# A change to a kernel

A Trainium2 kernel in raw Bass. Each change is traced through the code before it is run; then its result is given, and at the end why.

## The inputs

From the reference program:

~~~python
D_MODEL = 1024
BATCH = 1
SEQ = 512
DEPTH = 1
CHUNK = 64
D_MIX = D_MODEL
D_SSM = D_MIX // 2
D_ATT = D_MIX - D_SSM
SSM_GROUP = 16
N_SSM_GROUPS = D_SSM // SSM_GROUP
SSM_STATE = 64
HEAD_DIM = 64
N_HEADS = D_ATT // HEAD_DIM
LEFT_CHUNKS = 8
BAND = (LEFT_CHUNKS + 1) * CHUNK
MAX_REL = 128
D_FF = -(-8 * D_MODEL // (3 * 256)) * 256
D_IN = D_SSM + 3 * D_ATT
EPS = 1e-6
DT_MIN = 1e-3
DT_MAX = 1e-1
DEPTH_2 = 4
N_MIXERS = 3
SB_HEAD_DIM = 128
SB_HEADS = D_MODEL // SB_HEAD_DIM
DIFF_HALF_DIM = 128
DIFF_HEADS = D_MODEL // (2 * DIFF_HALF_DIM)
MEM_HEAD_DIM = 64
MEM_HEADS = 4
MEM_LEN = 256
MEM_WIDTH = MEM_HEADS * MEM_HEAD_DIM
MIX_WIDTH = D_MODEL
IN_WIDTH = 3 * MIX_WIDTH + MEM_WIDTH
OUT_IN_WIDTH = MIX_WIDTH + MEM_WIDTH
CONV_WIDTH = 3
D_FF_2 = -(-8 * D_MODEL // (3 * 256)) * 256
BLOCK_Q = 128
N_DIFF = (DEPTH_2 + 1) // 3
N_CONV = DEPTH_2 // 3
NORM_EPS = 1e-6
HEAD_NORM_EPS = 1e-5
LAMBDA_STD = 0.1
_drawn_inputs = setup_inputs
def setup_inputs(seed=0):
    out = dict(first_inputs(seed))
    for name, value in second_inputs(seed + 1).items():
        if name != "x":
            out[name + "_2"] = value
    return out
def setup_inputs(seed=0):
    import zlib
    import numpy as np
    out = dict(_drawn_inputs(seed))
    spreads = {}
    factors = {'ssm_lam_re': 8.0,
     'ssm_b_glu': 6.737,
     'lam_k1_2': 8.0,
     'g_diff_head_2': 4.678,
     'g_mem_2': 8.0,
     'g_final_2': 2.741}
    for name, (base, spread) in spreads.items():
        noise = np.random.default_rng([zlib.crc32(name.encode()), seed]).standard_normal(out[name].shape)
        drawn = base * np.exp(spread * noise) if base else spread * noise
        out[name] = __import__('jax').numpy.asarray(drawn.astype(out[name].dtype))
    for name, factor in factors.items():
        out[name] = (out[name] * factor).astype(out[name].dtype)
    return out
~~~

## The kernel

This version passes the check below. Parts that the changes do not touch are left out, as marked.

~~~python
import math
from contextlib import ExitStack
import concourse.bass as bass
from concourse import mybir
F32 = mybir.dt.float32
F32R = mybir.dt.float32r
ALU = mybir.AluOpType
ACT = mybir.ActivationFunctionType
AX = mybir.AxisListType
P = 128
T = 512
TT = T // P
# ... lines 13 to 17 left out
GRP, HG, NS = 32, 16, 64
ST = GRP * NS // P
NH1, DH1 = 8, 64
# ... lines 21 to 23 left out
MEM, MH, MD = 256, 4, 64
# ... lines 25 to 39 left out
ZQ = {0: 0, 2: 128, 3: 512, 1: 1024}
ZW = 1280
def wk(j):
    return T - P * j
def wq(i):
    return P * (i + 1)
# ... lines 46 to 64 left out
def at_slot(table, s, after=0):
# ... lines 66 to 84 left out
def build(nc, A, out, ext_dram):
    with ExitStack() as ctx:
        sems = {}
        def S(name):
            if name not in sems:
                sems[name] = ctx.enter_context(nc.semaphore(name))
            return sems[name]
        top = [1152]
        def at(name, offset, shape, dt=F32):
            return nc.alloc_sbuf_tensor_at(name, shape, dt, offset=offset)
# ... lines 95 to 127 left out
        rstdc = at("rstdc", place(TT * 4), [P, TT])
# ... lines 129 to 131 left out
        mx = at("mx", place(32), [P, 2, 4])
        ngm = at("ngm", place(2 * 16), [P, 2, 4])
# ... lines 134 to 140 left out
        skew = nc.dram_tensor("bias_skew", (NH1, P, 640), F32, kind="Internal").ap()
# ... lines 142 to 244 left out
        rs8 = at("rs8", place(TT * 4), [P, TT])
        assert top[0] <= 229344, top[0]
        pbuf = [at(f"pbuf{i}", H0 + 5120 * i, [P, ZW]) for i in range(2)]
        ptb = [at(f"ptb{i}", H0 + 10240 + 6144 * i, [P, ZW]) for i in range(2)]
        bsb = [rstd, sqacc]
# ... lines 250 to 284 left out
        def _(sp):
            x_rows = A["x"][0].rearrange("(t p) d -> p t d", p=P)
            sp.dma_start(rows_a[C_MIX1:C_MIX1 + 8, :], A["norm_mix_g"][0].rearrange("(t p) -> t p", p=P)).then_inc(S("x_part0"), 16)
            sp.dma_start(xtok[:, :, 0:256], x_rows[:, :, 0:256]).then_inc(S("x_part0"), 16)
            for k, name in ((0, "ssm_lam_re"), (1, "ssm_lam_im")):
                sp.dma_start(rows_s[0:ST, k, :], A[name][0].rearrange("(i g) s -> i (g s)", g=2)).then_inc(S("ssm_loaded"), 16)
            sp.dma_start(ldt[0:ST, :], A["ssm_log_dt"][0].rearrange("(i g) -> i g", g=2)).then_inc(S("ssm_loaded"), 16)
            sp.dma_start(xtok[:, :, 256:512], x_rows[:, :, 256:512]).then_inc(S("x_part1"), 16)
            def load(slot, kn, cn, src, need):
                dst = raw[:, slot, 0:kn * cn].rearrange("p (k n) -> p k n", n=cn)
                if need is not None:
                    sp.wait_ge(lo_made, need)
                sp.dma_start(dst, src).then_inc(loaded[slot], 16)
            def pair_loop(n, u0, kn, cn, src_of, peel=0, per=2):
                def turn(i):
                    where, need = [], []
                    for j in range(per):
                        w, k0, kk, c0, step = src_of(j)
                        where.append((w, k0, kk, c0 + step * i if isinstance(i, int) else sp.snap(i * step + c0)))
                        u = u0 + j
                        if isinstance(i, int):
                            v = u + per * i - 1
                            need.append(v if v > 0 else None)
                        else:
                            need.append(sp.snap(i * per + (u - 1)))
                    for j in range(per):
                        w, k0, kk, off = where[j]
                        load((u0 + j) % 2, kk, cn, w[:, k0:k0 + kk, bass.ds(off, cn)], need[j])
                loop(sp, n, turn, peel)
            def swiglu(u0, wg, g0, wu, u1, wd, between=None):
                pair_loop(FF // 256, u0, KD, 256, lambda j: ((wg, 0, KD, g0, 256), (wu, 0, KD, u1, 256))[j])
                if between:
                    between()
                pair_loop(2, u0 + 22, 4, 512, lambda j: (wd, 4 * j, min(4, KF - 4 * j), 0, 512), per=6)
            for half in range(2):
                dst = raw[:, 0, UNIT // 2 * half:UNIT // 2 * half + UNIT // 2].rearrange("p (k n) -> p k n", n=256)
                sp.dma_start(dst, w_in1[:, 4 * half:4 * half + 4, 0:256]).then_inc(loaded[0] if half else S("half_loaded"), 16)
            sp.dma_start(xtok[:, :, 512:1024], x_rows[:, :, 512:1024]).then_inc(S("x_part2"), 16)
            load(1, KD, 256, w_in1[:, :, 256:512], None)
            def small(dst, src):
                n_small[0] += 1
                sp.dma_start(dst, src).then_inc(S("small_loaded"), 16)
            def vec(c, name, n, w=None):
                v = A[name] if w is None else w
                small(rows_a[c:c + n, :], v)
            for c, name, n in ((C_FFN1, "norm_ffn_g", 8),
                               (C_SSM, "norm_ssm_out_g", 4), (C_ATT, "norm_att_out_g", 4),
                               (C_BGLU, "ssm_b_glu", 4), (C_DIFF, "g_diff_head_2", 2)):
                vec(c, name, n, A[name][0].rearrange("(t p) -> t p", p=P))
            for c, name in ((C_FIN1, "norm_final_g"), (C_MEM, "g_mem_2"), (C_FIN2, "g_final_2")):
                vec(c, name, 8, A[name].rearrange("(t p) -> t p", p=P))
            for c, name in ((C_MIX2, "g_mix_2"), (C_FFN2, "g_ffn_2")):
                vec(c, name, 32, A[name].rearrange("l (t p) -> (l t) p", p=P))
            vec(C_D, "ssm_d", 4, A["ssm_d"][0].rearrange("(t g) h -> t (g h)", t=4))
            for i, name in enumerate(("lam_q1_2", "lam_k1_2", "lam_q2_2", "lam_k2_2")):
                vec(C_LAM + i, name, 1, A[name])
            small(rows_b[0:24, :], A["conv_w_2"][0].rearrange("i (t p) -> (i t) p", p=P))
            for r, name in enumerate(("ssm_b_re", "ssm_b_im")):
                small(braw[:, r, :, :], A[name][0].rearrange("(i g) s h -> (g s) i h", g=2))
            for r, name in enumerate(("ssm_c_re", "ssm_c_im")):
                for d in range(2):
                    small(craw[:, r, :, d, :], A[name][0].rearrange("(c g) h s -> (g h) c s", c=4))
            for j in range(4):
                small(rows_d[0:ST, 32 * j:32 * j + 32], A["ssm_d"][0].rearrange("(i g) h -> i (g h)", g=2))
            small(ext[0:NH1, 383:639], A["attn_rel_bias"][0][:, 0:256])
            def in_unit(u):
                load(u % 2, KD, 256, w_in1[:, :, 256 * u:256 * u + 256], u - 1)
            in_unit(2)
            in_unit(3)
            sp.wait_ge(S("rows_ready"), 1)
# ... lines 355 to 362 stand in the diff
            def bias(h):
                if h >= 2:
                    sp.wait_ge(S("a1_s"), 4 * (h - 1))
                else:
                    sp.wait_ge(acc_free, 4)
                    sp.wait_ge(S("const_r"), 3)
                near = bass.AP(tensor=skew.tensor, offset=640 * P * h + 127, ap=[[639, P], [1, 448]])
                last = bass.AP(tensor=skew.tensor, offset=640 * P * h + 639 * 64 + 575, ap=[[639, 64], [1, 64]])
                sp.dma_start(bsb[h % 2][:, 0:448], near).then_inc(S(f"bias{h % 2}"), 16)
                sp.dma_start(bsb[h % 2][64:128, 448:512], last).then_inc(S(f"bias{h % 2}"), 16)
            def out1_unit(j):
                k0, c0 = 4 * (1 - j // 2), 512 * (j in (0, 3))
                load((U_OUT1 + j) % 2, 4, 512, w_out1[:, k0:k0 + 4, c0:c0 + 512], U_OUT1 + j - 1)
            bias(0)
            bias(1)
            load(U_GLU % 2, 4, 512, w_glu[:, 0:4, :], U_GLU - 1)
            out1_unit(0)
            for h in range(2, NH1):
                bias(h)
            for j in range(1, 4):
                out1_unit(j)
            def memory():
                sp.wait_ge(S("mix_ready"), 8)
                sp.dma_start(mtok[:, :, :], A["mem_2"][0].rearrange("(t p) d -> p t d", p=P)).then_inc(S("mem_loaded"), 16)
            swiglu(U_GU1, w_g1, 0, w_u1, 0, w_d1, memory)
            for l in range(NL):
                for j in range(2):
                    u = U_KV + 2 * l + j
                    load(u % 2, KD, 256, w_kv2[l][:, :, 256 * j:256 * j + 256], u - 1)
            for l in range(NL):
                u0 = u_layer(l)
                load(u0 % 2, KD, 256, w_in2[l][:, :, 3 * D:3 * D + 256], u0 - 1)
                pair_loop(2, u0 + 1, KD, 256, lambda j: (w_in2[l], 0, KD, D * (j % 3) + 256 * (j // 3), 512), per=6)
                pair_loop(2, u0 + L_O, 5, 256, lambda j: (w_o2[l], 5 * (j // 2), 5, 256 * (j % 2), 512), per=4)
                swiglu(u0 + L_GU, w_f2[l], 0, w_f2[l], FF, w_d2[l])
            out_rows = out[:, :].rearrange("(t p) d -> p t d", p=P)
            def store(t, d):
                sp.dma_start(out_rows[:, t:t + 2, 512 * d:512 * d + 512], otok[:, t:t + 2, 512 * d:512 * d + 512]).then_inc(S("stored"), 16)
            sp.wait_ge(S("out_first"), 2)
            store(0, 0)
            sp.wait_ge(S("out_second"), 2)
            store(0, 1)
            sp.wait_ge(S("out_first"), 4)
            store(2, 0)
            sp.wait_ge(S("out_second"), 3)
            sp.wait_ge(S("out_last"), 1)
            store(2, 1)
            sp.wait_ge(S("stored"), 64)
        @block.gpsimd
        def _(pool):
            g = nc.gpsimd
            g.memset(ident[:, :], 0.0).then_inc(const_step, 1)
# ... lines 415 to 444 left out
            link(g.tensor_scalar(pr(2), pr(2), RND, None, ALU.subtract))
# ... lines 446 to 462 left out
            def double_angle(so, vo, si, vi):
                link(g.tensor_tensor(pr(3), si, vi, ALU.mult))
                link(g.tensor_tensor(pr(4), si, si, ALU.mult))
                link(g.tensor_tensor(pr(3), si, pr(3), ALU.subtract))
# ... lines 467 to 487 left out
            for k in (2, 3, 4):
# ... lines 489 to 493 left out
                link(g.tensor_tensor(ne(k), pr(3), pr(4), ALU.subtract))
# ... lines 495 to 504 left out
            link(g.tensor_tensor(pr(13), pr(13), pr(14), ALU.subtract))
# ... lines 506 to 509 left out
            for r, o in ((0, pc_re), (1, pc_im)):
                link(g.tensor_tensor(t1, pw_re[:, :, 0:4], bcl(pr(12 + r), 4), ALU.mult))
                link(g.tensor_tensor(t2, pw_neg[:, :, 0:4], bcl(pr(13 - r), 4), ALU.mult))
                g.tensor_tensor(o[:, :, :], t1, t2, ALU.subtract if r else ALU.add).then_inc(S("pc_ready"), 1)
# ... lines 514 to 521 left out
            for n in range(4):
# ... lines 523 to 527 left out
                if n == 1:
# ... lines 529 to 533 left out
                    for b in bsb:
# ... lines 535 to 541 left out
        def _(act):
# ... lines 543 to 556 left out
            def residual(r, tiles=range(KD)):
                for t in tiles:
                    n = squares(r, t)
                    act.wait_ge(x_new, KD * r + t + 1)
                    if has_h(r):
                        a.activation(hh[:, t, :], x[:, t, :], ACT.Identity,
                                     scale=col(gain_col(r) + t)).then_inc(h_hi, 1)
# ... lines 564 to 566 left out
                    if r == 11:
                        a.activation(xg[:, t, :], x[:, t, :], ACT.Identity, scale=col(C_FIN2 + t)).then_inc(S("out_gain"), 1)
            def norm(r, b=6):
                act.wait_ge(ssum_done, r)
                a.activation(sd[:, :], bank(b + 1, TT), ACT.Sqrt, bias=epsc[:, :], scale=1.0 / D).then_inc(sd_ready, 1)
# ... lines 572 to 576 left out
            def memory_high(ks):
                for k in ks:
                    act.wait_ge(S("mem_tr"), k + 1)
                    a.activation(mh[:, k, :], bank(k % 4, MEM), ACT.Identity, scale=col(C_MEM + k)).then_inc(S("mem_hi"), 1)
# ... lines 581 to 608 left out
            def first_high(f):
                act.wait_ge(S("x_tr"), f + 1)
                a.activation(hh[:, f, :], bank((4, 5, 6, 7, 2, 3, 4, 5)[f]), ACT.Identity, scale=col(C_MIX1 + f)).then_inc(h_hi, 1)
# ... lines 612 to 620 left out
            a.activation(ssp[:, 2, :], ssp[:, 2, :], ACT.Exp).then_inc(S("exp_ready"), 1)
# ... lines 622 to 624 left out
            a.activation(rmod[:, :], prep[:, 0, :], ACT.Exp).then_inc(S("exp_ready"), 1)
# ... lines 626 to 633 left out
            a.activation(sd[:, :], sums[:, 0, :], ACT.Sqrt, bias=epsc[:, :], scale=1.0 / D).then_inc(sd_ready, 1)
            def v_rows(u, ts):
                for t in ts:
                    src = bank(2 * (u % 2) + t // 2, 256, 256 * (t % 2))
                    e = a.activation(v1[:, t, 256 * (u % 2):256 * (u % 2) + 256], src, ACT.Copy, scale=rstdc[:, t:t + 1])
                e.then_inc(S("in_taken"), 1)
            def small_vectors():
# ... lines 641 to 644 left out
                a.activation(gdiff[:, :], bank(4, 2, C_DIFF), ACT.Copy, scale=1.0 - LAMBDA_INIT).then_inc(S("cols_ready"), 1)
                for r in range(2):
                    src = bank(5 + r).rearrange("p (i g h) -> p i g h", i=ST, g=2)
                    for gi in range(2):
                        rows = slice(NS * gi, NS * gi + NS)
                        a.activation(cc[rows, r, :, :], src[rows, :, gi, :], ACT.Copy).then_inc(S("cc_ready"), 1)
# ... lines 651 to 666 left out
                        a.activation(utok[:, 4 * c:4 * c + 4, :, :], src, ACT.Copy).then_inc(S("utok_ready"), 1)
                if u == 4:
                    act.wait_ge(S("u_tr"), 2)
                    a.activation(ut[:, :, :].rearrange("p i c -> p (i c)"), bank(4, 4 * BANK), ACT.Copy).then_inc(S("ut_ready"), 1)
                    for half in range(2):
                        if half:
                            ahead(5)
                        act.wait_ge(S("bl_tr"), half + 1)
                        act.wait_ge(S("ext_stored"), 16)
                        a.activation(bl[:, 8 * half:8 * half + 8, :, :].rearrange("p i r n -> p (i r n)"), bank(4, 4 * BANK),
                                     ACT.Copy).then_inc(S("bl_ready"), 1)
            def half_square(n, c):
                m = 4 * n + c
                if m >= 2:
                    act.wait_ge(S("hn_sum"), m - 1)
                a.activation(sqb[:, m % 2, :], (ya, yg)[n][:, c, :], ACT.Square).then_inc(S("hn_sq"), 1)
            def half_root(n):
                act.wait_ge(S("hn_ssum"), n + 1)
                a.activation(hrst[:, :], bank(4 * n), ACT.Sqrt, bias=epsc[:, :], scale=1.0 / DS).then_inc(S("hn_sd"), 1)
            def gelu(c):
                act.wait_ge(S("yg_ready"), c + 1)
                a.activation(yg[:, c, :], yg[:, c, :], ACT.Gelu_apprx_tanh).then_inc(S("gelu"), 1)
                act.wait_ge(S("gelu"), c + 1)
                act.wait_ge(S("ssm_y"), 4)
                a.activation(gh[:, c, :], yg[:, c, :], ACT.Copy).then_inc(S("gelu_hi"), 1)
            def tap_rows(half):
                act.wait_ge(S("k_added"), half + 1)
                taps = bank(4, 2 * BANK).rearrange("p (i n) -> p i n", i=8)
                for q in range(4):
                    rows = slice(32 * (3 - q), 32 * (3 - q) + 32)
                    a.activation(tm[rows, 8 * half:8 * half + 8, 32 * q:P], taps[rows, :, 0:P - 32 * q], ACT.Copy).then_inc(S("t_rows"), 1)
            def probs_out(h):
                act.wait_ge(S("a1_tr"), h + 1)
                if h >= 2:
                    act.wait_ge(S("a1_pv"), h // 2)
                a.activation(ptb[h % 2][:, :], bank(3, ZW), ACT.Copy).then_inc(S("a1_pt"), 1)
            def att_square(c):
                act.wait_ge(S("ssm_t"), 14 * 4)
                act.wait_ge(S("ya_ready"), c + 1)
                half_square(0, c)
            act.wait_ge(S("v_first"), 1)
            v_rows(7, (0, 1))
            tap_rows(0)
            act.wait_ge(unit_used, 8)
            v_rows(7, (2, 3))
            def tokens_out(n):
                act.wait_ge(S("ssm_y"), n + 1)
                if n:
                    act.wait_ge(S("ssm_ytr"), n)
                src = bank(6).rearrange("p (i t r) -> p t i r", i=4, t=4)
                a.activation(ytok[:, :, :].rearrange("p t (i r) -> p t i r", i=4), src, ACT.Copy).then_inc(S("ytok_ready"), 1)
            def features_out(n):
# ... lines 719 to 728 stand in the diff
                for i in range(4):
                    z = pbuf[t % 2][:, ZQ[i]:ZQ[i] + wq(i)]
                    a.activation(z, z, ACT.Copy, scale=rec[:, t % 2, i:i + 1]).then_inc(S("a1_p"), 1)
            for t in range(NH1):
                exponentials(t)
                if t in (3, 5):
                    features_out((t - 1) // 2)
                if t:
                    probs_out(t - 1)
                if t == 2:
                    features_out(0)
                if t in (4, 6):
                    tokens_out(t // 2)
                if t < 4:
                    scaled(t)
                if t == 0:
                    tap_rows(1)
                    tokens_out(0)
                if t == 2:
                    tokens_out(1)
                if t in (1, 2):
                    ahead(5 + t)
                if t == 6:
                    att_square(0)
                    att_square(1)
            a.preload_act_table_set("gelu_apprx_tanh_and_others")
            probs_out(NH1 - 1)
            att_square(2)
            gelu(0)
            features_out(3)
            gelu(1)
            att_square(3)
            gelu(2)
            gelu(3)
            half_root(0)
            a.preload_act_table_set("sigmoid_and_others")
            for c in range(4):
                act.wait_ge(S("hn_y"), c + 1)
                a.activation(act2[:, 4 + c, 0, :], ya[:, c, :], ACT.Copy).then_inc(mix_hi, 1)
            for c in range(4):
                if c < 3:
                    act.wait_ge(S("glu_done"), c + 1)
                else:
                    act.wait_ge(unit_used, U_GLU + 1)
                a.activation(sig[:, c, :], bank(4 + c), ACT.Sigmoid, bias=col(C_BGLU + c)).then_inc(S("sig"), 1)
                if c:
                    act.wait_ge(S("y_gated"), c)
                    half_square(1, c - 1)
            act.wait_ge(S("y_gated"), 4)
            half_square(1, 3)
            ahead(U_GLU)
            half_root(1)
# ... lines 781 to 791 left out
            def memory_norm():
# ... lines 793 to 797 left out
                a.activation(rec[:, 0, 0:2], sums[:, 0, 0:2], ACT.Sqrt, bias=epsc[:, :], scale=1.0 / D).then_inc(S("mem_sd"), 1)
# ... lines 799 to 814 left out
            def memory_exp(l, h, src):
# ... lines 816 to 819 left out
                for i in range(4):
                    a.activation(mp[h % 2][:, i, :], src[:, MEM * i:MEM * (i + 1)], ACT.Exp, bias=ngm[:, h % 2, i:i + 1],
                                 scale=MD ** -0.5, accum_out=sums[:, h % 2, i:i + 1]).then_inc(S("m_exp"), 1)
# ... lines 823 to 847 left out
            def stick_slot(idx, s):
                for h in at_slot(KZ, s):
# ... lines 850 to 853 left out
                    a.activation(e[:, :], e[:, :], ACT.Exp, scale=-1.0).then_inc(S("k_e"), 1)
                    act.wait_ge(S("k_e"), 3 * n + 2)
                    a.activation(e[:, :], e[:, :], ACT.Ln, bias=1.0).then_inc(S("k_e"), 1)
# ... lines 857 to 865 left out
                for h in at_slot(KCUM, s):
                    act.wait_ge(S("k_cap"), 2 * (NH2 * idx + h + 1))
                    a.activation(az[h % 2][:, :], ps[:, 0:ZW], ACT.Exp).then_inc(S("k_a"), 1)
            def differential_slot(s):
                if s == DZ[0]:
                    act.wait_ge(S("d_lamsum"), 1)
                    a.activation(lam[:, 2:4], bank(3, 2), ACT.Exp).then_inc(S("d_lamexp"), 1)
                for c in range(2):
                    for hd in at_slot(DZ, s, 1 + c):
                        act.wait_ge(S("d_ngm"), 2 * hd + c + 1)
                        for i in range(4):
                            z = dp[c][:, ZQ[i]:ZQ[i] + wq(i)]
                            a.activation(z, z, ACT.Exp, bias=ngm[:, c, i:i + 1],
# ... lines 879 to 888 left out
                for hd in at_slot(DZ, s, 7):
# ... lines 890 to 892 left out
                    a.activation(ors[:, :], bank(3), ACT.Sqrt, bias=hepsc[:, :], scale=1.0 / 256).then_inc(S("d_sd"), 1)
# ... lines 894 to 939 left out
            a.activation(sd[:, :].rearrange("p (t n) -> p t n", n=1), sums_of, ACT.Sqrt, bias=epsc[:, :], scale=1.0 / D).then_inc(sd_ready, 1)
            act.wait_ge(rstd_ready, 34)
            act.wait_ge(S("out_turned"), 1)
            for t in range(3):
                a.activation(otok[:, t, 512:1024], bank(4 + t), ACT.Copy, scale=rstdc[:, t:t + 1]).then_inc(S("out_second"), 1)
        @block.vector
        def _(dve):
# ... lines 947 to 952 left out
            def low(u, i=0, per=0):
# ... lines 954 to 961 left out
                v.tensor_tensor(wlo[:, u % 2, 0:n], raw[:, u % 2, 0:n], whi[:, u % 2, 0:n].bitcast(F32),
                                ALU.subtract).then_inc(lo_made, 1)
# ... lines 964 to 966 left out
            def residual(r, wait, src, mode, before={}, after={}, flush=(), amid={}):
                def finish(t):
                    if has_h(r):
                        hn = KD * h_index(r) + t
                        dve.wait_ge(h_hi, hn + 1)
                        v.scalar_tensor_tensor(out=hl[:, t, :], in0=x[:, t, :], scalar=col(gain_col(r) + t),
                                               in1=hh[:, t, :].bitcast(F32), op0=ALU.mult,
                                               op1=ALU.subtract).then_inc(h_ready, 1)
# ... lines 975 to 1007 left out
            def norm(r, b=6, after_diag=None):
                dve.wait_ge(sd_ready, r + 1)
                v.reciprocal(rstdc[:, :], sd[:, :]).then_inc(rstd_ready, 1)
                dve.wait_ge(rstd_ready, 3 * r + 1)
                v.tensor_tensor(sqacc[:, :].rearrange("p (t n) -> p t n", t=TT), bc(ident[:, :], TT),
                                bcl(rstdc[:, :], P), ALU.mult).then_inc(rstd_ready, 1)
# ... lines 1014 to 1017 left out
            def swiglu(s, u0, gc, r):
                def turn(i):
# ... lines 1020 to 1033 left out
                    dve.wait_ge(silu_done, cnt(1, 11 * s + 1))
                    dve.wait_ge(acc_free, cnt(2, gc + 2))
                    v.tensor_tensor(us[:, :, :], us[:, :, :], gs[:, :, :], ALU.mult).then_inc(act_step, 1)
                    at_ = 2 * i if isinstance(i, int) else i * 2
                    dve.wait_ge(act_step, cnt(2, 22 * s + 1))
                    v.tensor_scalar(act2[:, bass.ds(at_, 2), 0, :], us[:, :, :], 1.0, None, ALU.mult).then_inc(act_step, 1)
                    dve.wait_ge(act_step, cnt(2, 22 * s + 2))
                    v.tensor_tensor(act2[:, bass.ds(at_, 2), 1, :], us[:, :, :],
                                    act2[:, bass.ds(at_, 2), 0, :].bitcast(F32), ALU.subtract).then_inc(act_ready, 1)
                    low(u0 + 3, i, 2)
                loop(dve, FF // 256, turn)
            def down_tile(u0, before, t):
                if t % 4 == 3:
                    dve.wait_ge(unit_used, u0 + 6 * (t // 4) + 6)
                else:
                    dve.wait_ge(resid_done, before + 3 * (t // 4) + t % 4 + 1)
            dve.wait_ge(S("gain_tr"), 1)
            v.tensor_copy(col(C_MIX1, 8), bank(2, 8)).then_inc(S("gain_ready"), 1)
            dve.wait_ge(S("gain_ready"), 1)
            def first_low(f):
                dve.wait_ge(h_hi, f + 1)
                v.scalar_tensor_tensor(out=hl[:, f, :], in0=bank((4, 5, 6, 7, 2, 3, 4, 5)[f]), scalar=col(C_MIX1 + f),
                                       in1=hh[:, f, :].bitcast(F32), op0=ALU.mult, op1=ALU.subtract).then_inc(h_ready, 1)
            def first_copy(f):
                v.tensor_copy(x[:, f, :], bank((4, 5, 6, 7, 2, 3, 4, 5)[f])).then_inc(x_new, 1)
            for f in range(2):
                first_low(f)
            dve.wait_ge(S("half_hi"), 1)
            v.tensor_tensor(wlo[:, 0, 0:UNIT // 2], raw[:, 0, 0:UNIT // 2], whi[:, 0, 0:UNIT // 2].bitcast(F32),
                            ALU.subtract).then_inc(S("half_lo"), 1)
            for f in range(2, 4):
                first_low(f)
            dve.wait_ge(S("ssm_loaded"), 48)
            for gi in range(2):
                ins = v.tensor_copy(rows_s[0:ST, 2, NS * gi:NS * gi + NS], ldt[0:ST, gi:gi + 1].broadcast_to([ST, NS]))
            ins.then_inc(S("rows_s_ready"), 1)
            dve.wait_ge(hi_made, 1)
            v.tensor_tensor(wlo[:, 0, UNIT // 2:UNIT], raw[:, 0, UNIT // 2:UNIT], whi[:, 0, UNIT // 2:UNIT].bitcast(F32),
                            ALU.subtract).then_inc(lo_made, 1)
            dve.wait_ge(S("ssp_tr"), 1)
            v.tensor_copy(ssp[:, :, :], bank(3, 48).rearrange("p (r i) -> p r i", r=3)).then_inc(S("ssp_ready"), 1)
            first_copy(0)
            first_copy(1)
            for f in range(4, KD):
                first_low(f)
            first_copy(4)
            first_copy(5)
            low(1)
            for f in (2, 3, 6, 7):
                first_copy(f)
            dve.wait_ge(sd_ready, 1)
            v.reciprocal(rstdc[:, :], sd[:, :]).then_inc(rstd_ready, 1)
# ... lines 1086 to 1092 stand in the diff
            dve.wait_ge(S("rstd_row"), 1)
            v.tensor_copy(rstd[:, :], bank(6)).then_inc(rstd_ready, 1)
            dve.wait_ge(rstd_ready, 3)
            pr = lambda k: prep[:, k, :]
            def double(n):
                m = min(n, NC - 1 - n)
                lo_r, lo_i = er[:, :, 1:1 + m], ei[:, :, 1:1 + m]
                hi_r, hi_i = er[:, :, n + 1:n + 1 + m], ei[:, :, n + 1:n + 1 + m]
                c, s = (e[:, :, n:n + 1].broadcast_to([P, ST, m]) for e in (er, ei))
                p1, p2 = (b[:, 0:ST * m].rearrange("p (i c) -> p i c", i=ST) for b in (sa, sb))
                v.tensor_tensor(p1, lo_i, s, ALU.mult)
                v.tensor_tensor(p2, lo_r, s, ALU.mult)
                v.tensor_tensor(hi_r, lo_r, c, ALU.mult)
                link(v.tensor_tensor(hi_i, lo_i, c, ALU.mult))
                v.tensor_tensor(hi_r, hi_r, p1, ALU.subtract)
                link(v.tensor_tensor(hi_i, hi_i, p2, ALU.add))
            def input_matrix():
                dve.wait_ge(S("bl_zero"), 8)
                for r in range(2):
                    dve.wait_ge(S("pc_ready"), 2)
                    p1, p2 = (b[:, :].rearrange("p (i s h) -> p i s h", i=ST, s=4) for b in (sa, sb))
                    w1, w2 = (b[:, :, :].rearrange("p i (s a) -> p i s a", a=1).broadcast_to([P, ST, 4, HG]) for b in (pc_re, pc_im))
                    b1, b2 = (braw[:, k, :, :].rearrange("p i (a h) -> p i a h", a=1).broadcast_to([P, ST, 4, HG]) for k in (r, 1 - r))
                    v.tensor_tensor(p1, w1, b1, ALU.mult)
                    link(v.tensor_tensor(p2, w2, b2, ALU.mult))
                    for gi in range(2):
                        rows = slice(NS * gi, NS * gi + NS)
                        v.tensor_tensor(bl_nat[rows, :, r, :, gi, :], p1[rows], p2[rows],
                                        ALU.add if r else ALU.subtract).then_inc(S("bl_made"), 1)
                    dve.wait_ge(S("bl_made"), 2 * (r + 1))
            def output_matrix(half):
                tiles = slice(8 * half, 8 * half + 8)
                for r in range(2):
                    p1, p2 = (b[:, 0:640].rearrange("p (i s h) -> p i s h", i=8, s=5) for b in (sa, sb))
                    w1, w2 = (b[:, tiles, :].rearrange("p i (s a) -> p i s a", a=1).broadcast_to([P, 8, 5, HG])
                              for b in ((pw_re, pw_neg), (pw_neg, pw_re))[r])
                    c1, c2 = (cc[:, k, tiles, :].rearrange("p i (a h) -> p i a h", a=1).broadcast_to([P, 8, 5, HG]) for k in range(2))
                    v.tensor_tensor(p1, w1, c1, ALU.mult)
                    link(v.tensor_tensor(p2, w2, c2, ALU.mult))
                    for gi in range(2):
                        rows = slice(NS * gi, NS * gi + NS)
                        v.tensor_tensor(cl[rows, tiles, r, :, gi, :], p1[rows], p2[rows],
                                        ALU.subtract if r else ALU.add).then_inc(S("cl_ready"), 1)
                    dve.wait_ge(S("cl_ready"), 4 * half + 2 * (r + 1))
            def flat(t):
                return t[:, :, :].rearrange("p i c -> p (i c)")
            def twist(n):
                b, tiles = 6 if n else 4, slice(4 * n, 4 * n + 4)
                c, s = flat(er[:, tiles, :]), flat(ei[:, tiles, :])
                dve.wait_ge(S("ssm_b"), n + 1)
                if n:
                    dve.wait_ge(S("ssm_t"), 14 * n)
# ... lines 1145 to 1153 left out
            def gather(n):
                dve.wait_ge(S("ssm_t"), 14 * n + 4)
                v.tensor_tensor(s1[:, :], s1[:, :], s2[:, :], ALU.add).then_inc(S("ssm_t"), 1)
                v.tensor_tensor(s3[:, :], s3[:, :], s4[:, :], ALU.subtract).then_inc(S("ssm_t"), 1)
                scan(n, 0)
            def state(n, r):
                dve.wait_ge(S("ssm_t"), 14 * n + 10 + 3 * r)
                p1, p2 = (t[:, :].rearrange("p (i c) -> p i c", i=4)[:, :, 0:NC - 1] for t in (s1, s3))
                v.tensor_tensor(st[r][:, n % 2, :, 1:NC], p1, p2, ALU.add if r else ALU.subtract).then_inc(S("ssm_t"), 1)
# ... lines 1163 to 1189 left out
            def probabilities(h):
                row_sums(h)
                for i in range(4):
                    z = pbuf[h % 2][:, ZQ[i]:ZQ[i] + wq(i)]
# ... lines 1194 to 1201 left out
            for u in range(8):
# ... lines 1203 to 1209 left out
                    else:
                        v.tensor_tensor(k1[:, 2 * (u % 2):2 * (u % 2) + 2, :], src.rearrange("p (a n) -> p a n", a=2),
                                        bc(rstd[:, :], 2), ALU.mult).then_inc(acc_free, 1)
                if 1 <= u < 6:
                    low(u + 2)
                if u == 0:
                    dve.wait_ge(S("angle_ready"), 4)
                    for n in (1, 2, 4, 8):
                        double(n)
                if u == 1:
                    dve.wait_ge(S("lam_square"), 1)
                    v.reciprocal(pr(18), pr(11)).then_inc(S("lam_inverse"), 1)
                    double(16)
                    double(32)
                if u == 2:
                    double(64)
                if u == 3:
                    input_matrix()
                if u == 4:
                    dve.wait_ge(S("cc_ready"), 4)
                    dve.wait_ge(S("cl_zero"), 10)
                    output_matrix(0)
                    output_matrix(1)
                if u == 5:
                    dve.wait_ge(S("cols_ready"), 4)
                    link(v.tensor_reduce(mask32[:, :], ident[:, :].rearrange("p (b r) -> p r b", b=4), AX.X, ALU.add))
                    v.tensor_tensor(diag_d[:, :, :], bc(mask32[:, :], ST), bcl(dcol[:, :], 32), ALU.mult).then_inc(S("diag_made"), 1)
                    dve.wait_ge(const_ready, 4)
                    v.tensor_copy(negtri[:, :], cst[:, :]).then_inc(S("const_r"), 1)
                    v.memset(sqacc[:, 0:P], -1.0).then_inc(S("const_r"), 1)
                    dve.wait_ge(S("const_r"), 2)
                    v.tensor_copy(negones[:, :], sqacc[:, 0:P]).then_inc(S("const_r"), 1)
                if u >= 6:
                    n = u - 6
                    twist(n)
                    if n:
                        tap_skip(0)
                    gather(n)
                    scan(n, 1)
                    dve.wait_ge(S("st_zero"), 2)
                    untwist(n, 0)
                    state(n, 0)
                    dve.wait_ge(S("ssm_t"), 14 * n + 11)
                    untwist(n, 1)
                    state(n, 1)
            dve.wait_ge(S("rs8_ready"), 1)
            for h in range(NH1):
                dve.wait_ge(S("a1_z"), h + 1)
                dve.wait_ge(S(f"bias{h % 2}"), 32 * (h // 2 + 1))
                dve.wait_ge(S("a1_corner"), 2)
                if h >= 2:
                    dve.wait_ge(S("a1_tr"), h - 1)
# ... lines 1262 to 1275 stand in the diff
                    take_pair((h - 4) // 2)
                if h in (0, 2):
                    twist(2 + h // 2)
                if h in (1, 3):
                    scan(2 + h // 2, 1)
                    untwist(2 + h // 2, 0)
                if h == 0:
                    tap_skip(1)
                if h < 4:
                    row_sums(h)
                if h in (0, 2):
                    gather(2 + h // 2)
                if h == 1:
                    second_states(2)
            def half_scale(n, src, g):
                dve.wait_ge(S("hn_sd"), n + 1)
                link(v.reciprocal(hrst[:, :], hrst[:, :]))
                for c in range(4):
                    v.scalar_tensor_tensor(out=src[:, c, :], in0=src[:, c, :], scalar=col(g + c), in1=hrst[:, :],
                                           op0=ALU.mult, op1=ALU.mult).then_inc(S("hn_y"), 1)
                    yield c
            def att_low(c):
                dve.wait_ge(mix_hi, c + 1)
                v.tensor_tensor(act2[:, 4 + c, 1, :], ya[:, c, :], act2[:, 4 + c, 0, :].bitcast(F32), ALU.subtract).then_inc(mix_ready, 1)
            def gelu_low(c):
                dve.wait_ge(S("gelu_hi"), c + 1)
                v.tensor_tensor(gl[:, c, :], yg[:, c, :], gh[:, c, :].bitcast(F32), ALU.subtract).then_inc(S("gelu_lo"), 1)
            half_sum(0, 0)
            dve.wait_ge(S("ssm_y"), 4)
            low(U_GLU)
            probabilities(NH1 - 1)
            take_pair(2)
            half_sum(0, 1)
            low(U_OUT1)
            gelu_low(0)
            half_sum(0, 2)
            take_pair(3)
            gelu_low(1)
            half_sum(0, 3)
            gelu_low(2)
            gelu_low(3)
            for c in half_scale(0, ya, C_ATT):
                if c:
                    att_low(c - 1)
            att_low(3)
            for c in range(4):
                dve.wait_ge(S("sig"), c + 1)
                v.tensor_tensor(yg[:, c, :], yg[:, c, :], sig[:, c, :], ALU.mult).then_inc(S("y_gated"), 1)
                if c:
                    half_sum(1, c - 1)
            half_sum(1, 3)
# ... lines 1327 to 1329 left out
            for c in range(4):
                dve.wait_ge(mix_hi, 4 + c + 1)
                hi, lo = (act2[:, c, k, :].rearrange("p (c t) -> p t c", t=4) for k in range(2))
                v.tensor_tensor(lo, yg[:, c, :].rearrange("p (t c) -> p t c", t=4), hi.bitcast(F32), ALU.subtract).then_inc(mix_ready, 1)
# ... lines 1334 to 1347 left out
            def memory_low_halves(ks):
                for k in ks:
                    dve.wait_ge(S("mem_hi"), k + 1)
                    v.scalar_tensor_tensor(out=ml[:, k, :], in0=bank(k % 4, MEM), scalar=col(C_MEM + k),
                                           in1=mh[:, k, :].bitcast(F32), op0=ALU.mult, op1=ALU.subtract).then_inc(S("mem_ready"), 1)
# ... lines 1353 to 1357 left out
            residual(2, lambda t: down_tile(U_DN1, 6, t), lambda t: bank(t), "add",
                     before={0: lambda: low(U_DN1 + 7), 4: second_half}, amid={5: lambda: low(U_DN1 + 13)}, flush=(3,))
# ... lines 1360 to 1365 left out
            def mix_low(slot, src, n):
                dve.wait_ge(mix_hi, n + 1)
                v.tensor_tensor(act2[:, slot, 1, :], src, act2[:, slot, 0, :].bitcast(F32), ALU.subtract).then_inc(mix_ready, 1)
            def memory_max(l, h, src):
                m = MH * l + h
                dve.wait_ge(S("m_z"), m + 1)
                link(v.tensor_reduce(mx[:, h % 2, :], src.rearrange("p (i n) -> p i n", i=4), AX.X, ALU.max))
                v.tensor_scalar(ngm[:, h % 2, :], mx[:, h % 2, :], -(MD ** -0.5), None, ALU.mult).then_inc(S("m_ngm"), 1)
# ... lines 1374 to 1393 left out
            def stick_slot(idx, m0, s):
# ... lines 1395 to 1404 left out
                for h in at_slot(KZ, s, 2):
                    dve.wait_ge(S("k_uh"), NH2 * idx + h + 1)
                    v.tensor_tensor(ul[h % 2][:, :], zu[h % 2][:, :], uh[h % 2][:, :].bitcast(F32), ALU.subtract).then_inc(S("k_ul"), 1)
# ... lines 1408 to 1414 left out
            def lambda_and_distance():
                for c in range(2):
                    v.tensor_tensor(lam[:, c:c + 1], col(C_LAM + 2 * c), col(C_LAM + 2 * c + 1), ALU.mult).then_inc(S("d_lam"), 1)
                link(v.tensor_reduce(lam[:, 5:6], mask[:, :], AX.X, ALU.add))
# ... lines 1419 to 1426 left out
            def differential_slot(m0, s):
# ... lines 1428 to 1431 left out
                for c in range(2):
                    for hd in at_slot(DZ, s, c):
# ... lines 1434 to 1437 left out
                        for i in range(4):
                            v.tensor_tensor(dp[c][:, ZQ[i]:ZQ[i] + wq(i)], ps[:, ZQ[i]:ZQ[i] + wq(i)],
                                            dbias[:, T - wq(i):T], ALU.add).then_inc(S("d_s"), 1)
                        for i in range(4):
                            dve.wait_ge(S("d_s"), 4 * m + i + 1)
                            v.tensor_reduce(mx[:, c, i:i + 1], dp[c][:, ZQ[i]:ZQ[i] + wq(i)], AX.X, ALU.max).then_inc(S("d_mx"), 1)
                        dve.wait_ge(S("d_mx"), 4 * (m + 1))
                        v.tensor_scalar(ngm[:, c, :], mx[:, c, :], -1.0, None, ALU.mult).then_inc(S("d_ngm"), 1)
                if s == DZ[0] + 1:
                    dve.wait_ge(S("d_lamexp"), 1)
                    link(v.tensor_tensor(lam[:, 4:5], lam[:, 3:4], lam[:, 2:3], ALU.subtract))
                    link(v.tensor_scalar(lam[:, 4:5], lam[:, 4:5], -LAMBDA_INIT, None, ALU.add))
                for hd in at_slot(DZ, s, 2):
                    dve.wait_ge(S("d_exp"), 8 * hd + 4)
                    link(v.reciprocal(rec[:, 0, :], sums[:, 0, :]))
                    for i in range(4):
                        z = dp[0][:, ZQ[i]:ZQ[i] + wq(i)]
                        v.tensor_scalar(z, z, rec[:, 0, i:i + 1], None, ALU.mult).then_inc(S("d_p"), 1)
                for hd in at_slot(DZ, s, 3):
# ... lines 1457 to 1459 left out
                    for i in range(4):
                        z = slice(ZQ[i], ZQ[i] + wq(i))
# ... lines 1462 to 1504 left out
            def out_pair(g, dst, scale=1.0):
                src = ps[:, 2 * BANK * (g % 2):2 * BANK * (g % 2) + 2 * BANK].rearrange("p (a n) -> p a n", a=2)
                v.scalar_tensor_tensor(out=dst, in0=src, scalar=scale, in1=bc(rstd[:, :], 2),
                                       op0=ALU.mult, op1=ALU.mult).then_inc(acc_free, 1)
            for l in range(NL):
# ... lines 1510 to 1526 left out
                else:
                    dve.wait_ge(unit_used, u0 + 2)
                    out_pair(1, qp[0][:, :, :], DH2 ** -0.5)
                    def out_half(n, half):
# ... lines 1531 to 1535 left out
                        if stream == 2:
                            ins = v.tensor_tensor(vp[p % 2][:, 2 * half:2 * half + 2, :], bank(4 + half).rearrange("p (t n) -> p t n", t=2),
                                                  bcl(rstdc[:, 2 * half:2 * half + 2], 256), ALU.mult)
# ... lines 1539 to 1580 left out
                residual(r + 1, lambda t: down_tile(u0 + L_DN, out_tiles_before(l) + 4, t), lambda t: bank(t), "add",
                         after={3: lambda: low(u0 + L_DN + 7)},
                         before={4: lambda: lows(u0 + L_DN + 8, u0 + L_DN + 13)}, flush=(3,))
                low(u0 + L_DN + 13)
            dve.wait_ge(sd_ready, 12)
            v.reciprocal(rstdc[:, :], sd[:, :]).then_inc(rstd_ready, 1)
            dve.wait_ge(rstd_ready, 34)
            dve.wait_ge(S("out_half"), 4)
            for t in range(TT):
                v.tensor_scalar(otok[:, t, 0:512], otok[:, t, 0:512], rstdc[:, t:t + 1], None, ALU.mult).then_inc(S("out_first"), 1)
            dve.wait_ge(S("out_turned"), 1)
            v.tensor_scalar(otok[:, 3, 512:1024], bank(7), rstdc[:, 3:4], None, ALU.mult).then_inc(S("out_last"), 1)
        @block.tensor
        def _(pe):
# ... lines 1595 to 1792 left out
            def values(f):
# ... lines 1794 to 1798 left out
                for j in range(4):
                    for r in range(2):
                        h = 2 * f + r
                        e = mm(ps[64 * r:64 * r + 64, 7 * BANK + P * j:8 * BANK], v1[:, j, DH1 * h:DH1 * h + DH1],
                               ptb[r][:, ZK[j]:ZK[j] + wk(j)], start=j == 0, stop=j == 3, skip_group_check=True)
                e.then_inc(S("a1_pv"), 1)
            def turned(h):
# ... lines 1806 to 1809 left out
                for i in range(4):
                    pe.wait_ge(S("a1_p"), 4 * h + i + 1)
                    for j in range(i + 1):
                        o = 3 * BANK + ZK[j] + P * (i - j)
                        e = tr(ps[:, o:o + P], pbuf[h % 2][:, ZQ[i] + P * j:ZQ[i] + P * j + P], ident[:, :])
                e.then_inc(S("a1_tr"), 1)
            def scores(h):
                f, rows = h // 2, slice(64 * (h % 2), 64 * (h % 2) + 64)
                if h:
                    pe.wait_ge(S("a1_s"), 4 * h)
                for i in (0, 2, 3, 1):
                    e = mm(ps[:, ZQ[i]:ZQ[i] + wq(i)], q1[rows, f, P * i:P * i + P], k1[rows, f, 0:wq(i)],
# ... lines 1822 to 1857 left out
            pe.wait_ge(S("a1_s"), 4 * NH1)
# ... lines 1859 to 1907 left out
            def swiglu(s, u0, gc, r):
# ... lines 1909 to 1914 left out
                def down(i):
                    for j in range(6):
# ... lines 1917 to 1921 left out
                        ends = feature_tiles(slot, lambda c: ps[:, bass.ds(base + 512 * c, 512)], AH, AL, kn=kn, n=4,
# ... lines 1923 to 1959 left out
            def memory_scores(l, m, b):
                f, a = divmod(m, 2)
                for i in range(2):
                    for r in range(2):
                        rows, t = slice(64 * r, 64 * r + 64), P * (2 * a + i)
                        e = mm(bank(b + r, MEM, MEM * i), mq[rows, f, t:t + P], km[rows, l, f, :], start=i == 0,
# ... lines 1966 to 2038 left out
            def differential_slot(m0, s):
# ... lines 2040 to 2061 left out
                for hd in at_slot(DZ, s, 5):
                    pe.wait_ge(S("d_p"), 8 * (hd + 1))
                    for j in (0, 1, 3, 2):
                        for i in range(j, 4):
                            o = ZK[j] + P * (i - j)
                            e = tr(ps[:, o:o + P], dp[0][:, ZQ[i] + P * j:ZQ[i] + P * j + P], ident[:, :])
                    e.then_inc(S("d_tr"), 1)
                for c in range(2):
                    for hd in at_slot(DZ, s, c):
# ... lines 2071 to 2078 left out
                        for i in (0, 2, 3, 1):
                            e = mm(ps[:, ZQ[i]:ZQ[i] + wq(i)], qp[hd % 2][:, c, P * i:P * i + P], kp[hd % 2][:, c, 0:wq(i)],
# ... lines 2081 to 2185 left out
def kernel(**inputs):
# ... lines 2187 to 2197 left out
    ext_dram = nc.dram_tensor("bias_rows", (NH1, 640), _mybir.dt.float32, kind="Internal").ap()
    build(nc, aps, out, ext_dram)
    r = _run(nc, [arrays], core_ids=[0])
    return r.results[0]["out_dram"].reshape(1, T, D)
~~~

## The check

Each version is built for the chip and then run in the instruction-level simulator with its race detector on. The run must end, and the outputs must be finite and agree with the reference within bounds. A version can fail by a data race, a semaphore race, a deadlock, NaN or inf, wrong values, a read of memory that it has not written, or a refusal by the build. The simulator fills memory that was never written with NaN and refuses most reads of bytes that still belong to an earlier tile. The race detector takes semaphore waits and drains, with what follows from them, as order. Queue order serves between TensorE's matmuls and transposes, except in the row-tile case below; on another engine it does not order a compute instruction's write after an earlier compute instruction's read, whatever the distance. It also counts as data races, when nothing orders them, two engines on one PSUM bank and 32-partition quadrant, reads included; two matmuls from different row tiles of one tiling mode into one bank and quadrant; and two Pool instructions in which different Q7 cores both read or both write the same 16 partitions, the cores being counted from each operand's start partition. A wait on an engine's compute instruction covers its earlier compute instructions. Most reads of SBUF or PSUM bytes last written under another tensor's name are refused, padding included.

## Change 1, to the kernel above

~~~diff
--- before.py
+++ after.py
@@ -355,8 +355,8 @@
             sp.dma_start(ext_dram[:, 0:639], ext[0:NH1, 0:639]).then_inc(S("ext_stored"), 16)
             in_unit(4)
             sp.wait_ge(S("ext_stored"), 16)
-            rows = bass.AP(tensor=ext_dram.tensor, offset=0, ap=[[640, NH1], [0, P], [1, 639]])
-            sp.dma_start(skew[:, :, 0:639], rows).then_inc(S("skewed"), 16)
+            rows = bass.AP(tensor=ext_dram.tensor, offset=127, ap=[[640, NH1], [0, P], [1, 512]])
+            sp.dma_start(skew[:, :, 127:639], rows).then_inc(S("skewed"), 16)
             for u in range(5, 8):
                 in_unit(u)
             sp.wait_ge(S("skewed"), 16)
@@ -719,10 +719,10 @@
                 act.wait_ge(S("ssm_ytr"), n + 1)
                 a.activation(yg[:, n, :], bank(6 if n else 7), ACT.Copy).then_inc(S("yg_ready"), 1)
             def exponentials(t):
-                act.wait_ge(S("a1_ngm"), t + 1)
                 for i in range(4):
+                    act.wait_ge(S("a1_mx"), 4 * t + i + 1)
                     z = pbuf[t % 2][:, ZQ[i]:ZQ[i] + wq(i)]
-                    a.activation(z, z, ACT.Exp, bias=ngm[:, t % 2, i:i + 1],
+                    a.activation(z, z, ACT.Exp, bias=mx[:, t % 2, i:i + 1], scale=-1.0,
                                  accum_out=sums[:, t % 2, i:i + 1]).then_inc(S("a1_exp"), 1)
             def scaled(t):
                 act.wait_ge(S("a1_rec"), t + 1)
@@ -1086,7 +1086,7 @@
             dve.wait_ge(rstd_ready, 1)
             v.tensor_tensor(sqacc[:, :].rearrange("p (t n) -> p t n", t=TT), bc(ident[:, :], TT),
                             bcl(rstdc[:, :], P), ALU.mult).then_inc(rstd_ready, 1)
-            v.tensor_scalar(rs8[:, :], rstdc[:, :], DH1 ** -0.5, None, ALU.mult).then_inc(S("rs8_ready"), 1)
+            v.tensor_scalar(rs8[:, :], rstdc[:, :], -(DH1 ** -0.5), None, ALU.mult).then_inc(S("rs8_ready"), 1)
             low(2)
             dve.wait_ge(S("small_loaded"), 16 * n_small[0])
             v.tensor_copy(ext[0:NH1, 0:383], ext[0:NH1, 383:384].broadcast_to([NH1, 383])).then_inc(S("rows_ready"), 1)
@@ -1262,14 +1262,12 @@
                 for i in range(4):
                     v.scalar_tensor_tensor(out=pbuf[h % 2][:, ZQ[i]:ZQ[i] + wq(i)],
                                            in0=ps[:, ZQ[i]:ZQ[i] + wq(i)], scalar=rs8[:, i:i + 1],
-                                           in1=bsb[h % 2][:, T - wq(i):T], op0=ALU.mult, op1=ALU.add).then_inc(S("a1_s"), 1)
+                                           in1=bsb[h % 2][:, T - wq(i):T], op0=ALU.mult, op1=ALU.subtract).then_inc(S("a1_s"), 1)
                 if h >= 5:
                     probabilities(h - 1)
                 for i in range(4):
                     dve.wait_ge(S("a1_s"), 4 * h + i + 1)
-                    v.tensor_reduce(mx[:, h % 2, i:i + 1], pbuf[h % 2][:, ZQ[i]:ZQ[i] + wq(i)], AX.X, ALU.max).then_inc(S("a1_mx"), 1)
-                dve.wait_ge(S("a1_mx"), 4 * (h + 1))
-                v.tensor_scalar(ngm[:, h % 2, :], mx[:, h % 2, :], -1.0, None, ALU.mult).then_inc(S("a1_ngm"), 1)
+                    v.tensor_reduce(mx[:, h % 2, i:i + 1], pbuf[h % 2][:, ZQ[i]:ZQ[i] + wq(i)], AX.X, ALU.min).then_inc(S("a1_mx"), 1)
                 if h == 4:
                     second_states(3)
                 if h in (4, 6):
~~~

### Trace

1. The diff, hunk by hunk.
- Hunk 1: the DRAM-to-DRAM replication of the bias rows changes from columns 0..638 to columns 127..638, in both `ext_dram` (source) and `skew` (destination). `skewed` is still raised by 16.
- Hunk 2: ACT `exponentials` waits on `a1_mx` per piece in place of `a1_ngm` per head. Its bias is `mx` rather than `ngm`, and its scale is -1.0.
- Hunk 3: `rs8` is written with a negated factor.
- Hunk 4: the DVE score evacuation uses ALU.subtract for op1, the reduce is a min, and the `ngm` operation with its `a1_mx` wait and `a1_ngm` increment is gone.

2. Hunk 1, the new copy by itself. The source is `offset=127, ap=[[640, NH1], [0, P], [1, 512]]`: head h reads `ext_dram` elements 640h+127 to 640h+638. The earlier store wrote `ext_dram[:, 0:639]`, and `sp.wait_ge(S("ext_stored"), 16)` precedes the copy. The destination `skew[:, :, 127:639]` is 8 x 128 x 512, the same shape as the source. Nothing goes out of bounds, no destination element is named twice, and a source may repeat. The copy itself is well formed.

3. Hunk 1, the readers. The only printed accesses of `skew` after the copy are `near` and `last` in `bias(h)`.
- `last`: offset 640·128h + 639·64 + 575, steps `[[639, 64], [1, 64]]`. For destination partition p = 64+k the flat position inside the head is 639p + 575 + c, which is row p, column 575 - p + c. At p=64 that is columns 511..574, at p=127 columns 448..511. All of these lie in 127..638 and are written.
- `near`: offset 640·128h + 127, steps `[[639, 128], [1, 448]]`. Partition p reads row p, columns 127 - p + c with c in 0..447. At p=0: columns 127..574, all written. At p=1: columns 126..573, so column 126 is outside the new write. At p=64: columns 63..510, 64 of them unwritten. At p=127: columns 0..447, 127 of them unwritten.

4. Does another line write `skew` columns 0..126? It is declared `kind="Internal"`, so no input fills it. The printed SP program has one write to it, the one changed. `ext[0:NH1, 0:383]` is filled by the DVE copy and stored in `ext_dram`, but those first 127 columns no longer reach `skew`. The left-out lines cannot be read here; the printed sequence of rows, `ext_stored`, `skewed` shows a single producer.

5. Are the unwritten positions used, or are they dead columns of the DMA? `bias(h)` puts `near` into `bsb[h % 2][:, 0:448]`. The evacuation reads `bsb[h % 2][:, T - wq(i):T]`. For i=0, wq=128, columns 384..511; at p=127, column 384 corresponds to skew column 384, written. For i=1, start 256: at p=127 the skew column is 256, written. For i=2, start 128: at p=127 the skew column is 128, written. For i=3, wq=512, start 0: at p=127, skew columns 0..126 feed z columns 0..126. The i=3 piece is thus a live consumer. In meaning, skew column 511 - distance stands for query 384+p against key c, and distances above 384 occur there: p=127, c=0 is distance 511. A triangle of 1+2+...+127 = 8128 elements per head is missing. The 8 left chunks of 64 span 512 positions, so these far keys are inside the band.

6. Could an engine write to `bsb` cover the triangle? The printed Pool fragment `for b in bsb:` with `a1_corner` is left out in detail. `near` is loaded into columns 0..447 of each buffer again for every head, so for h >= 2 any one-time fill there would be overwritten. Moreover the DMA reads the DRAM triangle itself whatever happens in SBUF. The suspicion stands: `bias(0)` reads DRAM that was never written, with NaN in it.

7. Hunks 2 to 4, arithmetic. `rs8` is now -(1/8)·rstd. z' = score·rs8 - bias = -(s), where s is the old sum. min z' = -max s. ACT computes exp(-1·z' + min z') = exp(s - max s). A mask value in the corner of `bsb` is negative for s, hence positive in z', so min ignores it and exp gives 0. `accum_out` sums the same values. The signs close.

8. Other readers of `rs8`: the only printed one is the `scalar=rs8[:, i:i+1]` evacuation. Left-out lines could hold another, but nothing printed suggests it. `rs8_ready` is still raised after the write.

9. Is `mx` ready when ACT reads it? Head t, piece i raises `a1_mx` to at least 4t+i+1. Head 0: values 1..4; head 3: 13..16; head 7: 29..32. ACT waits for exactly 4t+i+1, and the reduce increments in queue order on DVE, so the wait covers `mx[:, t%2, i]` and also the reduce's read of `pbuf` before ACT's in-place exp. A `[P,1]` fp32 bias pointer is what `ngm` was, so the operand is legal.

10. Is `mx[:, h%2]` overwritten too early? At head h+2 DVE first passes `dve.wait_ge(S("a1_tr"), h + 1)`. That count needs `turned(h)`, which waits for `a1_p` up to 4h+4; the scaling producing it follows the exponentials of head h. For h=0: `a1_tr` >= 1 needs `a1_p` = 4, after `a1_exp` for head 0. ACT's bias reads are finished, so the write after read is ordered.

11. Waits removed: `a1_mx` 4(h+1) on DVE protected only the deleted `tensor_scalar`. The `a1_ngm` wait was printed only in `exponentials`. `a1_s` still rises by 4 per head, so the PE waits `4 * h` and the bias waits `4 * (h - 1)` keep their meaning. No cycle appears. `ngm` and `mx` are rewritten later by the memory phase; the old `ngm` readers there have their own writers.

12. Weighing. The sign change and the dropped DVE step look sound. The narrowed replication is not: the diagonal read of `near` reaches down to column 0 while only columns 127 and up are written. It is met on every schedule, at the first bias load for head 0, before the scores can use it. If that DMA were let through, NaN would enter the i=3 piece and then appear as non-finite values; the first thing met is the read of never-written DRAM, so an uninitialised read is forecast ahead of a NaN report.

Verdict before the run: it reads memory that it has not written, or goes out of bounds (chance of passing: 3 in 100).

### Result

The version produced NaN or inf.

~~~text
NonfiniteError: bias_skew has 8128 nan elements, 14.174107142857142%
~~~

## Trying a fix

Steps 3 and 5 found it: the 8128 NaN elements of `bias_skew` are step 5's triangle for one head, and 8128 / (128 x 448) is the message's 14.174 percent, the region read by `near`. The copy needs columns 0 to 574, not 127 to 638.

~~~diff
--- before.py
+++ after.py
@@ -356,6 +356,6 @@
             in_unit(4)
             sp.wait_ge(S("ext_stored"), 16)
-            rows = bass.AP(tensor=ext_dram.tensor, offset=127, ap=[[640, NH1], [0, P], [1, 512]])
-            sp.dma_start(skew[:, :, 127:639], rows).then_inc(S("skewed"), 16)
+            rows = bass.AP(tensor=ext_dram.tensor, offset=0, ap=[[640, NH1], [0, P], [1, 575]])
+            sp.dma_start(skew[:, :, 0:575], rows).then_inc(S("skewed"), 16)
             for u in range(5, 8):
                 in_unit(u)
~~~

`near` reads columns 127 - p + c, which span 0 to 574, and `last` reads 448 to 574, so both now find written data while the copy stays narrower than 639 columns. `skewed` still rises by 16. The remaining risks are the negated scores and the earlier `exponentials`, never reached by the failing run. The pieces in `pbuf` are disjoint and the `a1_mx` counts exact; a left-out user of `rs8` or `a1_ngm` would break it. Chance of passing: 88 in 100.

The patched version passed the check.

The run confirms that columns 0 to 574 serve both readers of `skew`, and that the negated scores and `a1_mx` waits pass with them; it was not run on a chip. The patch cures the fault and adds no order. It gives up part of the narrowing: 575 columns are copied in place of the change's 512, still below the original 639. The forecast's left-out user of `rs8` or `a1_ngm` was a guess.

## Why change 1 failed

The rule comes from the check's text: memory that was never written is filled with NaN. A strided DRAM read therefore needs a write under every element that it names. Here the non-finite report is raised on that read. Before the change, the copy of columns 0 to 638 lay under the whole of `near`, at every partition.

On a chip (not run) the triangle would hold whatever lay in that DRAM. It lands in `bsb` columns 0 to 126, which the i=3 score piece uses, so real biases would be replaced. The harm follows from the code.

The trace in hindsight. The verdict before the run named the right cause but the wrong kind of failure. Steps 3 to 5 decided the cause. Step 12 is false in "an uninitialised read is forecast ahead of a NaN report": the simulator reported `NonfiniteError`.

Step 7 leaned on a mask value set in left-out lines, and step 10 on left-out lines for the heads that DVE scales. Step 8 left other `rs8` readers open. The patched version keeps the negated `rs8`, the min reduce and the `a1_mx` waits, and it passes, so these doubts are settled for the simulator.

To carry over. When a copy that fills a scratch DRAM tensor is narrowed, evaluate each reader's skewed access pattern at its first and last partition: a row step of 639 over rows of 640 moves one column lower per partition, so a start of 127 reaches column 0.
